# A change to a kernel

A Trainium2 kernel in raw Bass. Each change is traced through the code before it is run; then its result is given, and at the end why.

## The inputs

From the reference program:

~~~python
D_MODEL = 1024
BATCH = 1
SEQ = 256
DEPTH = 1
DEC_BATCH = 8
DEC_SEQ = 1
PAST_LEN = 2048
PAGE_SIZE = 128
POOL_WIDTH = D_MODEL // 2
POOL_GROUPS = 4
POOL_GROUP_DIM = POOL_WIDTH // POOL_GROUPS
POOL_WINDOWS = (2, 4, 8, 16)
POOL_HIST = max(POOL_WINDOWS) - 1
MLSTM_WIDTH = D_MODEL - POOL_WIDTH
MLSTM_HEADS = 4
HEAD_DIM = MLSTM_WIDTH // MLSTM_HEADS
CHUNK = 128
MIX_WIDTH = POOL_WIDTH + MLSTM_WIDTH
IN_COLS = POOL_WIDTH + 4 * MLSTM_WIDTH + 2 * MLSTM_HEADS
N_EXPERTS = 32
TOP_K = 4
D_FF = D_MODEL
SWIGLU_ALPHA = 1.702
SWIGLU_LIMIT = 7.0
MOE_BLOCK = 128
PLE_DIM = 256
DN_ALPHA = (2 * DEPTH) ** 0.25
DN_BETA = (8 * DEPTH) ** -0.25
LN_EPS = 1e-5
F32 = jnp.float32
kernel_name = 'hybrid_pool_mlstm_moe_deepnorm_step'
_drawn_inputs = setup_inputs
def setup_inputs(seed: int = 0) -> dict:
    key = jax.random.key(seed)
    ks = jax.random.split(key, 27)
    def nrm(k, shape, s):
        return s * jax.random.normal(k, shape, F32)
    H, dh = MLSTM_HEADS, HEAD_DIM
    return {
        'x_prompt': nrm(ks[0], (BATCH, SEQ, D_MODEL), 1.0),
        'x_sample': nrm(ks[1], (DEC_BATCH, DEC_SEQ, D_MODEL), 1.0),
        'state_pool': nrm(ks[2], (DEPTH, DEC_BATCH, POOL_HIST, POOL_WIDTH), 1.0),
        'state_mlstm_C': nrm(ks[3], (DEPTH, DEC_BATCH, H, dh, dh), 0.1),
        'state_mlstm_n': nrm(ks[4], (DEPTH, DEC_BATCH, H, dh), 0.1),
        'state_mlstm_m': nrm(ks[5], (DEPTH, DEC_BATCH, H), 0.5),
        'p_prompt': nrm(ks[6], (DEPTH, BATCH, SEQ, PLE_DIM), 1.0),
        'p_sample': nrm(ks[7], (DEPTH, DEC_BATCH, DEC_SEQ, PLE_DIM), 1.0),
        'w_in': nrm(ks[8], (DEPTH, D_MODEL, IN_COLS), D_MODEL ** -0.5),
        'b_i': nrm(ks[9], (DEPTH, H), 0.1),
        'b_f': jax.random.uniform(ks[10], (DEPTH, H), F32, 3.0, 6.0),
        'w_pool': nrm(ks[11], (DEPTH, POOL_GROUPS, POOL_GROUP_DIM, POOL_GROUP_DIM), POOL_GROUP_DIM ** -0.5),
        'pool_scale': 1.0 + nrm(ks[12], (DEPTH, POOL_WIDTH), 0.1),
        'mh_g': 1.0 + nrm(ks[13], (DEPTH, MLSTM_WIDTH), 0.1),
        'w_out': nrm(ks[14], (DEPTH, MIX_WIDTH, D_MODEL), DN_BETA * MIX_WIDTH ** -0.5),
        'ln1_g': 1.0 + nrm(ks[15], (DEPTH, D_MODEL), 0.1),
        'ln1_b': nrm(ks[16], (DEPTH, D_MODEL), 0.02),
        'w_router': nrm(ks[17], (DEPTH, D_MODEL, N_EXPERTS), D_MODEL ** -0.5),
        'b_router': nrm(ks[18], (DEPTH, N_EXPERTS), 0.01),
        'w_mlp1': nrm(ks[19], (DEPTH, N_EXPERTS, D_MODEL, 2 * D_FF), D_MODEL ** -0.5),
        'b_mlp1': nrm(ks[20], (DEPTH, N_EXPERTS, 2 * D_FF), 0.02),
        'w_mlp2': nrm(ks[21], (DEPTH, N_EXPERTS, D_FF, D_MODEL), DN_BETA * D_FF ** -0.5),
        'b_mlp2': nrm(ks[22], (DEPTH, N_EXPERTS, D_MODEL), 0.02),
        'ln2_g': 1.0 + nrm(ks[23], (DEPTH, D_MODEL), 0.1),
        'ln2_b': nrm(ks[24], (DEPTH, D_MODEL), 0.02),
        'w_ple': nrm(ks[25], (DEPTH, PLE_DIM, D_MODEL), DN_BETA * PLE_DIM ** -0.5),
        'w_ple_gate': nrm(ks[26], (DEPTH, D_MODEL, D_MODEL), D_MODEL ** -0.5),
    }
def setup_inputs(seed=0):
    import zlib
    import numpy as np
    out = dict(_drawn_inputs(seed))
    spreads = {}
    factors = {'b_router': 3.347, 'b_mlp1': 8.0, 'b_mlp2': 6.29, 'ln2_b': 2.974}
    for name, (base, spread) in spreads.items():
        noise = np.random.default_rng([zlib.crc32(name.encode()), seed]).standard_normal(out[name].shape)
        drawn = base * np.exp(spread * noise) if base else spread * noise
        out[name] = __import__('jax').numpy.asarray(drawn.astype(out[name].dtype))
    for name, factor in factors.items():
        out[name] = (out[name] * factor).astype(out[name].dtype)
    return out
~~~

## The kernel

This version passes the check below. Parts that the changes do not touch are left out, as marked.

~~~python
from contextlib import ExitStack
import numpy as np
import concourse.bass as bass
from concourse import mybir
F32 = mybir.dt.float32
BF16 = mybir.dt.bfloat16
I32 = mybir.dt.int32
U32 = mybir.dt.uint32
ALU = mybir.AluOpType
ACT = mybir.ActivationFunctionType
AX = mybir.AxisListType
P = 128
D = 1024
KD = D // P
SEQ = 256
SAMPLES = 8
TOK = SEQ + SAMPLES
# ... lines 18 to 24 left out
EXPERTS = 32
# ... lines 26 to 28 left out
BLOCK = 64
PASSES = -(-TOK // BLOCK)
STEP = 4
TABLE = PASSES * EXPERTS + 2 * STEP
# ... lines 33 to 35 left out
PADS = 8 - 4
ALPHA = 2.0 ** 0.25
EPS = 1e-5
# ... lines 39 to 45 stand in the diff
LAST_PAIRS = (2, 3)
COLUMNS_IN = (0, 512, 1024, 1536, 2048)
T_U, T_Q, T_K, T_V, T_O = range(0, 20, 4)
TILES = 20
ORDER = (0, 2, 1)
C_ID, C_CAUSAL, C_BEFORE, C_ONES, C_SLOT = 0, 128, 256, 384, 512
C_EXP = C_SLOT + BLOCK
C_HIST = C_EXP + EXPERTS
C_CNT = C_HIST + 4 * SAMPLES
C_LIM = C_CNT + 4 * 16
C_BLK = C_LIM + 4
C_EPS = C_BLK + PASSES
# ... lines 58 to 61 left out
C_END = C_PLACE + TABLE
# ... lines 63 to 84 left out
def build(nc, consts, x_prompt, x_sample, state_pool, state_C, state_n, state_m, p_prompt, p_sample,
# ... lines 86 to 89 left out
    with ExitStack() as ctx:
# ... lines 91 to 93 left out
        def sem(name):
            if name not in sems:
                sems[name] = ctx.enter_context(nc.semaphore(name))
            return sems[name]
        ctx.enter_context(nc.allow_non_contiguous_dma(reason="gate columns and small states"))
        ring = sb("ring", [P, SLOTS, SLOT])
        cst = sb("cst", [P, C_END])
# ... lines 101 to 103 left out
        proj = sb("proj", [P, TILES, TOK])
# ... lines 105 to 112 left out
        ln1_row = pool_side[:, 0:D]
# ... lines 114 to 122 left out
        bank = [ctx.enter_context(nc.psum_tensor(f"bank{b}", [P, 512], F32)) for b in range(8)]
# ... lines 124 to 135 left out
        xtok = xreg[:, 0:3 * D].rearrange("p (c d) -> p c d", c=3)
# ... lines 137 to 168 left out
        stack4 = cst[:, C_BEFORE + 2 * EXPERTS:C_BEFORE + 3 * EXPERTS]
# ... lines 170 to 194 left out
        SMALL_OUTS = 8
# ... lines 196 to 205 left out
        off = [0]
        def part(n):
            off[0] += n
            return moe[:, off[0] - n:off[0]]
        late.append(part(SLOT))
        pos_table = part(3 * TABLE).rearrange("p (c n) -> p c n", c=3)
        gate_table = part(3 * GTABLE).rearrange("p (c n) -> p c n", c=3)
        onehot = part(3 * BLOCK).rearrange("p (c s) -> p c s", c=3)
        xgT = part(512).rearrange("p (q h s) -> p q h s", q=4, h=2)
        assert off[0] <= T_O * TOK
        Cfin = xgT.rearrange("p q h s -> p (q h s)").rearrange("p (h d) -> p h d", h=HEADS)
        routing_at = off[0]
        padded = part(3 * (EXPERTS + PADS)).rearrange("p (c e) -> p c e", c=3)
        logits = padded[:, :, 0:EXPERTS]
        others = part(EXPERTS + PADS)
        row_term = part(3 * EXPERTS).rearrange("p (c e) -> p c e", c=3)
        weight = part(3 * EXPERTS).rearrange("p (c e) -> p c e", c=3)
        top = part(3 * 8).rearrange("p (c k) -> p c k", c=3)
        peak = part(3)
        idx4 = part(4)
        gsum = part(4)
        gate_sum = part(6).rearrange("p (c k) -> p c k", c=3)
        logit_parts = part(P + SAMPLES + P)
        LOGIT_PARTS = {0: logit_parts[:, 0:P], 2: logit_parts[:, P:P + SAMPLES], 1: logit_parts[:, P + SAMPLES:]}
        places = part(3 * 2 * EXPERTS).rearrange("p (c r e) -> p c r e", c=3, r=2)
        assert off[0] <= TILES * TOK
        off[0] = routing_at
        glu = part(256)
        lin = part(256)
        sig = part(256)
        act_out = part(512)
        assert off[0] <= TILES * TOK
        part_high = moe[0:SAMPLES, routing_at:routing_at + D // 2].bitcast(BF16)
        part_mid = moe[0:SAMPLES, routing_at + D // 2:routing_at + D].bitcast(BF16)
        sample_row = ring[0:SAMPLES, 3, 0:D]
        early_wple = lnreg[:, 0:2 * D].rearrange("p (k n) -> p k n", k=2)
# ... lines 242 to 244 left out
        hotT = mix_flat[:, 512:512 + 2 * TOK].rearrange("p (b t) -> p b t", b=2)
        combine_in = mix_flat[:, 0:512 + 2 * TOK]
        embedded_rows = mix_flat[:, 1088:1088 + D]
        embedded_samples = hist_mix[:, 768:1024]
        aT = wpool[:, :, :]
        sample_parts = xtok[0:3 * 32, 2, :].bitcast(BF16)[:, 0:D]
        xg_of_fours = hist_mix[:, 0:512].rearrange("p (x a) -> p a x", a=4)
        sample_sum = hist_mix[:, 512:768]
        onehot16 = sb("onehot16", [3 * 32, BLOCK], BF16)[:, :]
        sel = sb("sel", [3 * EXPERTS, 2, P], BF16)
        place_parts = sb("place_parts", [2 * EXPERTS, TOK], BF16)[:, :]
        far_row = place_parts[0:1, 0:3 * EXPERTS]
        extra = sb("extra", [P, 1], I32)
        wrout = sb("wrout", [P, KD, EXPERTS])
        x1T = xT
        total = xT[:, :, :].rearrange("p k n -> p (k n)")[:, 0:2 * D].rearrange("p (c d) -> p c d", c=2)
# ... lines 261 to 295 left out
        LAST_LOGITS = bank[0][:, 256:256 + P]
# ... lines 297 to 307 left out
        before = [2 if s < 4 else 1 if s < 10 else 0 for s in range(SLOTS)]
        @block.sync
        def _(sp):
            for c in (0, 1, 2):
                t0, n = CHUNKS[c]
                src = x_prompt[0, t0:t0 + n, :] if c < 2 else x_sample[:, 0, :]
                sp.dma_start(xtok[0:n, c, :], src).then_inc(sem(f"x_in{c}"), 16)
# ... lines 315 to 327 left out
            sp.dma_start(cst[:, C_ID + P:C_END], consts[:, C_ID + P:C_END]).then_inc(sem("cst_in"), 16)
# ... lines 329 to 379 left out
            def load_late(u):
                sp.dma_start(late[u], unit_weights(EXPERTS - 2 * STEP, u)).then_inc(sem("late_in"), 16)
# ... lines 382 to 387 left out
            for c in range(2):
                sp.dma_start(xtok[:, c, :], x_prompt[0, c * P:(c + 1) * P, :]).then_inc(sem("x_again"), 16)
            sp.wait_ge(sem("rest_cleared"), 1)
            sp.dma_start(xtok[0:SAMPLES, 2, :], x_sample[:, 0, :]).then_inc(sem("x_again"), 16)
# ... lines 392 to 414 left out
            for n in range(SLOTS, UNITS * STEP, 2):
                sp.wait_ge(sem("units_used"), n - SLOTS + 2)
                load_next(n)
            def load_body(e, done, closing=0):
                for n in range(0, UNITS * STEP, 4):
                    j, u = divmod(n, UNITS)
                    if closing == 1 and j == 0 and u == 0:
# ... lines 422 to 424 left out
                    elif closing == 2 and j in LAST_PAIRS:
# ... lines 426 to 429 left out
                        sp.wait_ge(sem("units_used"), done + (n - SLOTS + 4))
                        sp.dma_start(quad_place(slot_of(n)), quad_weights(e + j, u)).then_inc(sem(f"slot{slot_of(n)}"), 16)
            bodies = EXPERTS // STEP
# ... lines 433 to 439 stand in the diff
                    load_body(last - STEP, b * (EXPERTS * UNITS) - 2 * STEP * UNITS)
                    load_body(last, b * (EXPERTS * UNITS) - STEP * UNITS)
                    with sp.Fori(0, bodies - 2) as i:
                        load_body(i * STEP, b * (EXPERTS * UNITS) + i * (STEP * UNITS))
            sp.nop()
            used = npass * (EXPERTS * UNITS)
            load_body(last - STEP, used - 2 * STEP * UNITS, 1)
            load_body(last, used - STEP * UNITS, 2)
# ... lines 448 to 461 left out
            for i, src in enumerate((ln2_g, ln2_b)):
                sp.dma_start(ring[:, 15, D * i:D * i + D], src.partition_broadcast(P).rearrange("p o d -> p (o d)"))\
# ... lines 464 to 474 left out
            sp.wait_ge(sem("small_out"), 16 * SMALL_OUTS)
        @block.tensor
        def _(pe):
# ... lines 478 to 638 left out
            pe.wait_ge(sem("wsum_ready"), 2)
# ... lines 640 to 647 left out
            def turn_quarter(quarter):
                pe.wait_ge(sem("rows_summed"), 5 + quarter)
                if quarter:
                    pe.wait_ge(sem("x1T_done"), 4)
                for k in range(2):
                    kk = 4 + 2 * quarter + k
                    last = pe.transpose(QUARTERS[quarter][:, k * P:k * P + P], xtok[:, 1, kk * P:(kk + 1) * P], ident)
                last.then_inc(sem("x1T_ps"), 1)
            def mix(c, banks, ks, halves=(0, 1)):
                t0, n = CHUNKS[c]
                for half in halves:
# ... lines 659 to 662 left out
                    if ks[-1] == KD - 1:
                        last.then_inc(sem("mix_ps"), 1)
            def turn_rows(c, half, ready):
                n = CHUNKS[c][1]
                pe.wait_ge(sem("rows_summed"), ready)
                b, at = TURNED[c][half]
                for k in range(4 if c < 2 else KD):
                    kk = 4 * half + k
                    width = n if c == 2 else P
                    last = pe.transpose(b[:, at + k * width:at + k * width + n],
                                        xtok[0:n, c, kk * P:(kk + 1) * P], ident[0:n, 0:n])
# ... lines 674 to 682 left out
            def router_early():
                pe.wait_ge(sem("x1T_done"), 4)
                for k in range(4):
                    last = pe.matmul(logits_bank[1][32 * k:32 * k + EXPERTS, 0:P], wrout[:, k, :], x1T[:, k, P:2 * P],
# ... lines 687 to 696 stand in the diff
                                     wrout[:, k, :].unsqueeze(1).to_broadcast([P, 4, EXPERTS]), start=False, stop=(k == KD - 1))
                if ks[-1] == KD - 1:
                    last.then_inc(sem("logits_ps"), 1)
            def logit_rows(i):
# ... lines 701 to 703 left out
                pe.matmul(logits_bank[c][0:n, P:P + EXPERTS], LOGIT_PARTS[c], stack4, start=True, stop=True)\
# ... lines 705 to 733 left out
            last.then_inc(sem("pT_ps"), 1)
# ... lines 735 to 746 left out
            pe.wait_ge(sem("wsum_ready"), 2)
# ... lines 748 to 754 left out
            pe.wait_ge(sem("mask_ready"), 1)
            pe.matmul(FIRST_PLACES[0], ones16[0:1, :], far_row[:, 0:EXPERTS], start=True, stop=False)
            pe.matmul(FIRST_PLACES[0], before16, mask[:, 0, :], start=False, stop=True).then_inc(sem("pos_ps"), 1)
            mix(1, second, range(6, KD), (1,))
            def keep_dense(times):
                for _ in range(times):
                    pe.matmul(bank[1][:, 0:P], ident, ident, start=True, stop=True)
            def early_embedding(half, ks):
                for k in ks:
                    last = pe.matmul(EMBED_BANKS[1][half][:, :], early_pT[:, k, 0:P],
                                     early_wple[:, k, 512 * half:512 * half + 512], start=(k == 0), stop=(k == 1))
                if ks[-1] == 1:
                    last.then_inc(sem("ple_ps"), 1)
# ... lines 768 to 773 left out
            def count_places(a):
                m = CHUNKS[a][1]
                pe.matmul(FIRST_PLACES[1], (before16 if a == 1 else ones16)[0:m, :], mask[0:m, a, :], start=False, stop=False)
                return pe.matmul(bank[3][:, 3 * EXPERTS:4 * EXPERTS], ones16[0:m, :], mask[0:m, a, :],
                                 start=False, stop=(a == 1))
            def gather_part(c, part_):
                m = CHUNKS[c][1]
                for h in range(2):
                    at = 512 * h + 256 * part_
                    last = pe.matmul(GATHER_PARTS[part_][BLOCK * h:BLOCK * (h + 1), :], onehot[0:m, c, 0:BLOCK],
                                     xtok[0:m, c, at:at + 256], start=(c == 0), stop=(c == 1))
                return last
            router_early()
            pe.wait_ge(sem("mask_ready"), 2)
            pe.wait_ge(sem("mix2_done"), 4)
            pe.wait_ge(sem("onehot_ready"), 2)
            pe.matmul(FIRST_PLACES[2], ones16[0:1, :], far_row[:, 0:EXPERTS], start=True, stop=False)
            pe.matmul(FIRST_PLACES[2], ones16, mask[:, 0, :], start=False, stop=False)
# ... lines 792 to 799 stand in the diff
            count_places(2)
            pe.wait_ge(sem("ln1_ready"), 4)
# ... lines 802 to 813 stand in the diff
                        if c < 2:
                            where, rows_ = onehot[0:m, c, 0:BLOCK], xtok[0:m, c, 512 * h:512 * h + 512]
                        else:
# ... lines 817 to 819 left out
            def turn_places():
                pe.wait_ge(sem("passes_ready"), 1)
# ... lines 822 to 824 left out
                last.then_inc(sem("pos_ps"), 1)
            def spread_places(parity):
                pe.matmul(bank[5][:, 0:TOK], sel[0:2 * EXPERTS, parity, :], place_parts, start=True, stop=True)\
                  .then_inc(sem("hotT_ps"), 1)
            def combine(c, buffer, banks=(bank[7], bank[4])):
                if c < 2:
                    for h in range(2):
                        half = slice(BLOCK * h, BLOCK * (h + 1))
                        last = pe.matmul(banks[h][:, :], hotT[half, buffer, c * P:(c + 1) * P], eout[half, :],
                                         start=True, stop=True)
                else:
                    for q in range(4):
                        for h in range(2):
                            half = slice(BLOCK * h, BLOCK * (h + 1))
                            last = pe.matmul(banks[h][32 * q:32 * q + SAMPLES, 0:P], hotT[half, buffer, SEQ:TOK],
# ... lines 840 to 845 left out
            def landed(u, i4, closing, opening):
                s = slot_of(u)
                if opening:
                    if u % 2 == 0:
                        pe.wait_ge(sem(f"slot{s}"), 16 * (before[s] + landings(u)))
                elif closing == 2 and u // UNITS in LAST_PAIRS:
                    if u % 4 == 2:
                        seen = STEP * UNITS // SLOTS + sum(slot_of(v) == s for v in range(UNITS * LAST_PAIRS[0], u + 1))
                        pe.wait_ge(sem(f"slot{s}"), 16 * (before[s] + seen))
                    elif u % 4 == 0:
                        pe.wait_ge(sem(f"slot{s}"), i4 * 12 + 16 * (before[s] + landings(u) - (s == slot_of(0))))
                elif u % 4 == 0:
                    missing = 1 if closing and s == slot_of(0) else 0
                    pe.wait_ge(sem(f"slot{s}"), i4 * 12 + 16 * (before[s] + landings(u) - missing))
            def first_columns(rows_, t, q):
# ... lines 861 to 870 stand in the diff
                        pe.matmul(first_bank(t, q), sel[:, j % 2, 0:BLOCK],
                                  first_columns(bias_parts[:, 0:2 * FF], t, q), start=True, stop=False)
                def product(k, rows_, q):
# ... lines 874 to 877 left out
                for k in range(KD):
# ... lines 879 to 882 left out
                    if closing == 1 and j == 0 and k < len(late):
                        pe.wait_ge(sem("late_in"), 16 * len(late))
                        rows_ = late[k]
                    elif closing == 1 and j == 0 and k == len(late):
# ... lines 887 to 893 stand in the diff
                        product(k, rows_, 1).then_inc(sem("units_used"), 1)
                    elif k == KD - 2:
                        product(k, ring[:, s, :], 0)
                    else:
# ... lines 898 to 924 stand in the diff
                    pe.wait_ge(sem("onehot_ready"), n * 3 + 6)
                    gather(n + 1)
                    pe.wait_ge(sem("hotT_done"), n + 1)
                    spread_places((j + 1) % 2)
                if final_one:
                    for _ in range(2):
                        pe.matmul(bank[2][:, 0:384], ident, xtok[:, 0, 0:384], start=True, stop=True)
# ... lines 932 to 936 left out
                if not final_one:
# ... lines 938 to 944 left out
                for k in range(8):
                    u = UNITS * j + 8 + k // 2
                    s = slot_of(u)
                    if k % 2 == 0:
                        landed(u, i4, closing, opening)
# ... lines 950 to 960 left out
            gather_part(1, 1).then_inc(sem("gathered"), 1)
            keep_dense(2)
            pe.wait_ge(sem("xg_copied"), 2)
# ... lines 964 to 976 stand in the diff
            pe.wait_ge(sem("p_in"), 48)
            pe.wait_ge(sem("h_read"), npass * (2 * EXPERTS) + 1)
            pe.wait_ge(sem("xgT_done"), npass * (EXPERTS * KD))
            for k in range(2):
                last = pe.transpose(P_BANK[:, k * P:(k + 1) * P], ring[:, 5, k * P:(k + 1) * P], ident)
            last.then_inc(sem("pT_ps"), 1)
            pe.wait_ge(sem("out_done"), npass * EXPERTS + 1)
            done = npass * (3 * EXPERTS)
            pe.wait_ge(sem("comb_read"), done + 1)
            pe.wait_ge(sem("hotT_done"), npass * EXPERTS)
            combine(0, (STEP - 1) % 2, LAST_BANKS[0])
            combine(2, (STEP - 1) % 2, LAST_BANKS[2])
            pe.wait_ge(sem("xg_copied"), npass * EXPERTS + 1)
            combine(1, (STEP - 1) % 2, LAST_BANKS[1])
# ... lines 991 to 1033 left out
            pe.wait_ge(sem("ple_done"), 5)
# ... lines 1035 to 1045 left out
        def _(dve):
            counts = {}
            def step(ins, name="dve_chain"):
                counts[name] = counts.get(name, 0) + 1
                ins.then_inc(sem(name), 1)
                dve.wait_ge(sem(name), counts[name])
            TT = dve.tensor_tensor
            TS = dve.tensor_scalar
            STT = dve.scalar_tensor_tensor
# ... lines 1055 to 1069 left out
            def more(ins, name="dve_chain"):
                counts[name] = counts.get(name, 0) + 1
                ins.then_inc(sem(name), 1)
# ... lines 1073 to 1185 left out
            dve.engine_nop().then_inc(sem("vtok_done"), 1)
# ... lines 1187 to 1195 left out
            dve.wait_ge(sem("dve_chain"), counts["dve_chain"])
            dve.engine_nop().then_inc(sem("num_done"), 1)
# ... lines 1198 to 1201 left out
            def head(c, num, dsum):
# ... lines 1203 to 1209 left out
                dve.wait_ge(sem("dve_chain"), counts["dve_chain"])
                for h in range(HEADS):
                    more(dve.bn_aggr(h_mv[:, h, :], h_bn[:, h, :]), "h_mv_ready")
                dve.wait_ge(sem("h_mv_ready"), counts["h_mv_ready"])
# ... lines 1214 to 1229 left out
            dve.memset(xtok[:, 2, 0:D // 2], 0.0).then_inc(sem("rest_cleared"), 1)
# ... lines 1231 to 1236 left out
            dve.wait_ge(sem("dve_chain"), counts["dve_chain"])
# ... lines 1238 to 1241 left out
            dve.wait_ge(sem("dve_chain"), counts["dve_chain"])
            dve.engine_nop().then_inc(sem("num_done"), 1)
# ... lines 1244 to 1248 left out
            dve.wait_ge(sem("dve_chain"), counts["dve_chain"])
# ... lines 1250 to 1277 left out
            def moments(c, name):
                n = CHUNKS[c][1]
                width = 24 if c == 1 else 12
                dve.wait_ge(sem("dve_chain"), counts["dve_chain"])
# ... lines 1282 to 1297 left out
            def route(i):
# ... lines 1299 to 1307 left out
                dve.wait_ge(sem("dve_chain"), counts["dve_chain"])
# ... lines 1309 to 1315 left out
            def peak_of(i):
                c = ORDER[i]
                n = CHUNKS[c][1]
                more(TS(peak[0:n, c:c + 1], top[0:n, c, PADS:PADS + 1], -1.0, None, ALU.mult), "top_ready")
            def gates_of(i):
                c = ORDER[i]
                n = CHUNKS[c][1]
                dve.wait_ge(sem("top_exp"), i + 1)
                step(dve.tensor_tensor_reduce(weight[0:n, c, :], weight[0:n, c, :], mask[0:n, c, :], 1.0, 0.0, ALU.mult,
                                              ALU.add, gate_sum[0:n, c, 0:1]))
                step(dve.reciprocal(gate_sum[0:n, c, 1:2], gate_sum[0:n, c, 0:1]), "gate4_ready")
# ... lines 1327 to 1351 left out
            dve.wait_ge(sem("pos_ps"), 1)
# ... lines 1353 to 1362 left out
            dve.wait_ge(sem("pos_ps"), 3)
# ... lines 1364 to 1366 left out
            def one_hot(n, parity):
# ... lines 1368 to 1370 left out
                TT(onehot16, cst[0:3 * 32, C_SLOT:C_SLOT + BLOCK],
                   pos_table[0:3 * 32, 2, bass.ds(n, 1)].to_broadcast([3 * 32, BLOCK]), ALU.is_equal)\
                  .then_inc(sem("onehot_ready"), 1)
                dve.tensor_copy(sel[:, parity, :], cst[0:3 * EXPERTS, bass.ds(n + C_SEL, 1)]
                                .to_broadcast([3 * EXPERTS, P])).then_inc(sem("onehot_ready"), 1)
            def hot_turned(n, parity):
                dve.wait_ge(sem("hotT_ps"), n + 1)
                TS(hotT[:, parity, :], bank[5][:, 0:TOK], cst[:, bass.ds(n + C_PLACE, 1)], None, ALU.is_equal)\
                  .then_inc(sem("hotT_done"), 1)
            def turned(n):
                dve.wait_ge(sem("xgT_ps"), n + 1)
                for k in range(KD):
                    q, h = k % 4, k // 4
                    TS(xgT[:, q, h, :], bank[6][:, :].rearrange("p (q h s) -> p q h s", q=4, h=2)[:, q, h, :],
                       ln1_rows_of_fours[:, 0, 4 * h + q:4 * h + q + 1], ln1_rows_of_fours[:, 1, 4 * h + q:4 * h + q + 1],
                       ALU.mult, ALU.add).then_inc(sem("xgT_done"), 1)
            def accumulate(c, n, ins_bank):
                if c < 2:
                    for h in range(2):
                        s = slice(512 * h, 512 * h + 512)
                        ins = STT(total[:, c, s], ins_bank[h][:, :], gate_table[:, c, bass.ds(n, 1)], total[:, c, s],
                                  ALU.mult, ALU.add)
                else:
                    for h in range(2):
                        s = slice(P * h, P * h + P)
# ... lines 1396 to 1403 stand in the diff
                dve.wait_ge(sem("out_done"), n + 1)
                if j == 0:
                    dve.wait_ge(sem("sample_moved"), 5)
                if not final_one:
# ... lines 1408 to 1413 stand in the diff
                    if q == 0:
                        dve.wait_ge(sem("first_half"), n + 1)
                    else:
                        dve.wait_ge(sem("units_used"), n * UNITS + 8)
                    hb = bank[q][:, :].rearrange("p (f two) -> p two f", two=2)
                    dve.wait_ge(sem("act_ready"), n * 2 + q)
                    TS(glu, hb[:, 0, :], LIMIT, None, ALU.min).then_inc(sem("halves_ready"), 1)
                    TS(lin, hb[:, 1, :], LIMIT, -LIMIT, ALU.min, ALU.max).then_inc(sem("halves_ready"), 1)
                    dve.wait_ge(sem("halves_ready"), n * 4 + 2 * q + 2)
                    STT(lin, lin, 1.0, glu, ALU.add, ALU.mult).then_inc(sem("h_read"), 1)
                    dve.wait_ge(sem("h_read"), n * 2 + q + 2)
                    dve.wait_ge(sem("sig_ready"), n * 2 + q + 1)
                    TT(act_out.rearrange("p (a q x) -> p q x a", a=4, q=2)[:, q], lin.rearrange("p (x a) -> p x a", a=4),
                       sig.rearrange("p (x a) -> p x a", a=4), ALU.mult).then_inc(sem("act_ready"), 1)
                if not final_one:
                    hot_turned(n + 1, (j + 1) % 2)
                    turned(n + 1)
                dve.wait_ge(sem("comb_read"), n * 3 + 4)
            dve.wait_ge(sem("dve_chain"), counts["dve_chain"])
            dve.engine_nop().then_inc(sem("h_read"), 1)
# ... lines 1434 to 1477 stand in the diff
                expert(npass * EXPERTS - STEP + j, j, j == STEP - 1)
            done = npass * (3 * EXPERTS)
            def last_sum(c):
                for half in range(2):
                    s = slice(512 * half, 512 * half + 512)
                    step(STT(total[:, c, s], LAST_BANKS[c][half][:, :], gate_table[:, c, bass.ds(npass * EXPERTS, 1)],
                             total[:, c, s], ALU.mult, ALU.add))
                    half_stats(c, half, total[:, c, s])
                dve.engine_nop().then_inc(sem("comb_read"), 1)
            def normalise(i, c):
# ... lines 1488 to 1490 left out
                for s in (slice(0, 512), slice(512, 1024)):
                    x = final(c, n)[:, s]
                    z = x if c < 2 else sample_row[:, s]
                    more(TS(x, z, row_mv[c][0:n, 0:1], row_rstd[c][0:n, :], ALU.subtract, ALU.mult), "ln2_ready")
            def affine(i, c):
# ... lines 1496 to 1501 left out
                step(TT(x, x, ring[0:n, 15, 0:D], ALU.mult))
                step(TT(x, x, ring[0:n, 15, D:2 * D], ALU.add))
            def output(c, s, sig, embedded, rows=None):
# ... lines 1505 to 1507 left out
                dve.wait_ge(sem("ple_done"), embedded)
# ... lines 1509 to 1520 left out
            dve.wait_ge(sem("sample_moved"), 11)
# ... lines 1522 to 1534 left out
        def _(act):
# ... lines 1536 to 1555 left out
            act.copy(gate_parts, bank[6][:, 0:TOK]).then_inc(sem("gates_done"), 1)
            act.wait_ge(sem("gates_ps"), 2)
            act.wait_ge(sem("gate_in"), 48)
            act.activation(gates[:, :], bank[6][0:2 * HEADS, 0:TOK], ACT.Identity, bias=gbias).then_inc(sem("gates_done"), 1)
# ... lines 1560 to 1637 left out
            def ln1_rows(i, c, turned):
                n = CHUNKS[c][1]
                act.wait_ge(sem("ln1_scale"), i + 1 if c != 1 else i + 2)
                act.wait_ge(sem("x1T_ps"), turned)
# ... lines 1642 to 1647 left out
            def turned_rows(c, half, count):
                t0, n = CHUNKS[c]
                b, at = TURNED[c][half]
                ks, width = (4, P) if c < 2 else (KD, n)
# ... lines 1652 to 1660 left out
            def parts_out(i):
                c = ORDER[i]
                act.wait_ge(sem("part_ps"), i + 1)
                act.copy(LOGIT_PARTS[c], logits_bank[c][:, 0:CHUNKS[c][1]]).then_inc(sem("part_done"), 1)
# ... lines 1665 to 1670 left out
            act.wait_ge(sem("pT_ps"), 1)
# ... lines 1672 to 1692 left out
            act.wait_ge(sem("pos_ps"), 2)
# ... lines 1694 to 1705 left out
            def embedded_early(half):
                act.wait_ge(sem("ple_ps"), half + 1)
                act.copy(embedded_rows[:, 512 * half:512 * half + 512], EMBED_BANKS[1][half][:, :]).then_inc(sem("ple_done"), 1)
            def expert(n, j, final_one=False):
                for q in range(2):
                    act.wait_ge(sem("halves_ready"), n * 4 + 2 * q + 1)
                    act.activation(sig, glu, ACT.Sigmoid, scale=SIG).then_inc(sem("sig_ready"), 1)
                if not final_one:
                    act.wait_ge(sem("gathered"), n + 3)
                    act.copy(hist_mix[:, 0:512], bank[2][:, :]).then_inc(sem("xg_copied"), 1)
                act.wait_ge(sem("aT_ps"), n + 1)
                act.copy(aT, bank[3][:, :].rearrange("p (m s) -> p m s", m=4)).then_inc(sem("aT_done"), 1)
                act.wait_ge(sem("units_used"), n * UNITS + UNITS)
                act.copy(eout, bank[4][:, :]).then_inc(sem("out_done"), 1)
# ... lines 1720 to 1727 left out
            act.wait_ge(sem("gates_table"), 2)
            for q in range(1, 4):
                act.copy(gate_table[32 * q:32 * q + SAMPLES, 2, :], gate_table[0:SAMPLES, 2, :])\
                   .then_inc(sem("sample_moved"), 1)
            act.wait_ge(sem("sample_begun"), 4)
            act.copy(part_high, xtok[0:SAMPLES, 2, :]).then_inc(sem("part_cast"), 1)
# ... lines 1734 to 1739 stand in the diff
            act.copy(sample_parts[32:32 + SAMPLES, :], part_mid).then_inc(sem("sample_moved"), 1)
# ... lines 1741 to 1759 stand in the diff
            act.wait_ge(sem("pT_ps"), 2)
            act.copy(pT, P_BANK.rearrange("p (k t) -> p k t", k=2)).then_inc(sem("pT_done"), 1)
            act.activation(warm, eps, ACT.Sqrt)
# ... lines 1763 to 1766 left out
            def turned_x2(i, c, ks):
                t0, n = CHUNKS[c]
                for k in ks:
# ... lines 1770 to 1774 left out
            def embedded():
                for half in range(2):
                    act.wait_ge(sem("ple_ps"), 4 + half)
                    act.copy(ring[:, 0, 512 * half:512 * half + 512], EMBED_BANKS[0][half][:, :]).then_inc(sem("ple_done"), 1)
# ... lines 1779 to 1787 left out
            act.wait_ge(sem("comb_read"), npass * (3 * EXPERTS) + 3)
# ... lines 1789 to 1791 left out
                   .then_inc(sem("sample_moved"), 1)
# ... lines 1793 to 1797 left out
            for q in range(4):
                act.copy(ring[0:SAMPLES, 2, 256 * q:256 * q + 256], embedded_samples[32 * q:32 * q + SAMPLES, :])\
                   .then_inc(sem("ple_done"), 1)
# ... lines 1801 to 1807 left out
        def _(pool):
            chain = [0]
            def step(ins):
                chain[0] += 1
                ins.then_inc(sem("pool_chain"), 1)
                pool.wait_ge(sem("pool_chain"), chain[0])
# ... lines 1814 to 1817 left out
            for g, w in enumerate(WINDOWS):
# ... lines 1819 to 1839 left out
                pool.engine_nop().then_inc(sem("z_ready"), 1)
# ... lines 1841 to 1848 left out
            pool.engine_nop().then_inc(sem("scq_parts"), 1)
            pool.wait_ge(sem("wrout_in"), 96)
            pool.wait_ge(sem("hist_done"), 1)
            step(pool.tensor_tensor(wbeta, wrout[:, :, :],
                                    ln1_cols[:, 1, :].unsqueeze(2).to_broadcast([P, KD, EXPERTS]), ALU.mult))
            step(pool.tensor_tensor(wrout[:, :, :], wrout[:, :, :],
                                    ln1_cols[:, 0, :].unsqueeze(2).to_broadcast([P, KD, EXPERTS]), ALU.mult))
            pool.engine_nop().then_inc(sem("wr_ready"), 1)
            pool.wait_ge(sem("sbc_done"), 1)
            by_states(Cst, Cst, scol[:, 0, :].unsqueeze(2).to_broadcast([P, STATES, HD]), ALU.mult)
            pool.wait_ge(sem("sbc_done"), 2)
            pool.wait_ge(sem("kb_in"), 16)
            by_states(kb, kb, scol[:, 1, :].unsqueeze(2).to_broadcast([P, STATES, HD]), ALU.mult)
            by_states(Cst, Cst, kb, ALU.add)
            pool.engine_nop().then_inc(sem("Cnew_done"), 1)
            pool.wait_ge(sem("cfin_done"), 3)
            pool.dma_start(pool_sample[0, :, HIST - 1, :], urow[HIST:HIST + SAMPLES, :]).then_inc(sem("small_out"), 16)
            pool.dma_start(C_prompt[0, 0].rearrange("h v k -> v h k"), Cfin).then_inc(sem("small_out"), 16)
            pool.dma_start(n_prompt[0, 0], ncol_out[:, :]).then_inc(sem("small_out"), 16)
            pool.dma_start(m_prompt[0].rearrange("b h -> h b"), m2).then_inc(sem("small_out"), 16)
            pool.wait_ge(sem("srow_ready"), 3)
            pool.dma_start(n_sample[0].rearrange("b h k -> (b h) k"), srow[:, SN, :]).then_inc(sem("small_out"), 16)
            pool.dma_start(m_sample.rearrange("o b h -> (b h) o"), s_col[S_M]).then_inc(sem("small_out"), 16)
            pool.dma_start(pool_sample[0, :, 0:HIST - 1, :], state_pool[0, :, 1:HIST, :]).then_inc(sem("small_out"), 16)
            pool.dma_start(pool_prompt[0, 0], urow[0:HIST, :]).then_inc(sem("small_out"), 16)
            step(pool.memset(gate_table, 0.0))
            step(pool.memset(gate_table[:, :, 0:1], ALPHA))
            pool.engine_nop().then_inc(sem("gates_table"), 1)
            pool.wait_ge(sem("mix_ps"), 3)
# ... lines 1878 to 1887 stand in the diff
                .then_inc(sem("ln1_scale"), 1)
            for i, c in enumerate(ORDER):
                n = CHUNKS[c][1]
                table = gate_table[0:n, c, 1:1 + PASSES * EXPERTS].rearrange("p (b e) -> p b e", b=PASSES)
                pool.wait_ge(sem("gate4_ready"), i + 1)
                step(pool.tensor_scalar(table, weight[0:n, c, :].unsqueeze(1).to_broadcast([n, PASSES, EXPERTS]),
                                        gate_sum[0:n, c, 1:2], None, ALU.mult))
            pool.engine_nop().then_inc(sem("gates_table"), 1)
            rows_ = xtok[0:SAMPLES, 2, :]
            pool.wait_ge(sem("sample_begun"), 4)
            pool.wait_ge(sem("gathered"), 2)
            pool.wait_ge(sem("part_cast"), 1)
            pool.tensor_tensor(rows_, rows_, part_high, ALU.subtract).then_inc(sem("part_rest"), 1)
            pool.wait_ge(sem("part_cast"), 2)
            pool.tensor_tensor(sample_parts[64:64 + SAMPLES, :], rows_, part_mid, ALU.subtract).then_inc(sem("part_rest"), 1)
            pool.wait_ge(sem("total_ready"), 2)
# ... lines 1904 to 1908 left out
OUTPUTS = [(1, SEQ, D), (SAMPLES, 1, D), (1, 1, HIST, 4 * P), (1, 1, HEADS, HD, HD), (1, 1, HEADS, HD), (1, 1, HEADS),
# ... lines 1910 to 1923 left out
~~~

## The check

Each version is built for the chip and then run in the instruction-level simulator with its race detector on. The run must end, and the outputs must be finite and agree with the reference within bounds. A version can fail by a data race, a semaphore race, a deadlock, NaN or inf, wrong values, a read of memory that it has not written, or a refusal by the build. The simulator fills memory that was never written with NaN and refuses most reads of bytes that still belong to an earlier tile.

## Change 1, to the kernel above

~~~diff
--- before.py
+++ after.py
@@ -39,7 +39,6 @@
 LIMIT = 7.0
 SIG = 1.702
 SLOTS = 16
-COMBINE_AT = ((1, 3, 5), (3, 5, 6))
 SLOT = 2048
 UNITS = 12
 FIRST = 4
@@ -433,7 +432,7 @@
             last = (bodies - 1) * STEP
             with sp.Fori(1, bodies - 2) as i:
                 load_body(i * STEP, i * (STEP * UNITS))
-            sp.wait_ge(sem("passes_ready"), 1)
+            sp.wait_ge(sem("passes_ready"), 2)
             npass = sp.value_load(extra[0:1, 0:1], min_val=0, max_val=PASSES - 1) + 1
             with sp.If(npass > 1):
                 with sp.Fori(1, npass) as b:
@@ -687,10 +686,10 @@
                                      start=True, stop=True)
                 last.then_inc(sem("part_ps"), 1)
             def router_late(ks, done):
-                if ks[0] == 4:
+                if ks == ():
                     pe.wait_ge(sem("part_done"), 3)
-                    pe.matmul(LAST_LOGITS.rearrange("p (r e) -> p r e", r=4), LOGIT_PARTS[1],
-                              stack4.unsqueeze(1).to_broadcast([P, 4, EXPERTS]), start=True, stop=False)
+                    return pe.matmul(LAST_LOGITS.rearrange("p (r e) -> p r e", r=4), LOGIT_PARTS[1],
+                                     stack4.unsqueeze(1).to_broadcast([P, 4, EXPERTS]), start=True, stop=False)
                 pe.wait_ge(sem("x1T_done"), done)
                 for k in ks:
                     last = pe.matmul(LAST_LOGITS.rearrange("p (r e) -> p r e", r=4), x1T[:, k, P:2 * P],
@@ -792,8 +791,9 @@
             pe.matmul(FIRST_PLACES[2], before16[0:SAMPLES, :], mask[0:SAMPLES, 2, :], start=False, stop=True)\
               .then_inc(sem("pos_ps"), 1)
             turn_quarter(0)
+            router_late((), 4)
+            turn_quarter(1)
             router_late((4, 5), 5)
-            turn_quarter(1)
             router_late((6, 7), 6)
             pe.matmul(FIRST_PLACES[1], ones16[0:1, :], far_row[:, 0:EXPERTS], start=True, stop=False)
             count_places(0)
@@ -802,12 +802,11 @@
             pe.wait_ge(sem("onehot_ready"), 2)
             gather_part(0, 0)
             gather_part(0, 1)
+            pe.wait_ge(sem("mask_ready"), 3)
+            count_places(1).then_inc(sem("pos_ps"), 1)
             pe.wait_ge(sem("early_hot"), 3)
             gather_part(2, 0)
             gather_part(2, 1)
-            pe.wait_ge(sem("mask_ready"), 3)
-            count_places(1).then_inc(sem("pos_ps"), 1)
-            keep_dense(1)
             def gather(n):
                 for c, (_, m) in enumerate(CHUNKS):
                     for h in range(2):
@@ -861,10 +860,9 @@
                 return rows_.rearrange("p (x t i) -> p t x i", t=2, i=8)[:, t, BLOCK * q:BLOCK * (q + 1), :]
             def first_bank(t, q):
                 return bank[q][BLOCK * t:BLOCK * (t + 1), :].rearrange("p (x i) -> p x i", i=8)
-            def expert(n, j, closing=0, opening=False):
+            def expert(n, j, closing=0, opening=False, middle=False):
                 i4 = n - j
                 final_one = closing == 2 and j == STEP - 1
-                first_one = opening and j == 0
                 pe.wait_ge(sem("h_read"), n * 2 + 1)
                 for t in range(2):
                     for q in range(2):
@@ -887,7 +885,7 @@
                         pe.wait_ge(sem(f"slot{s}"), 16 * (before[s] + 1))
                     else:
                         landed(u, i4, closing, opening)
-                    if k == COMBINE_AT[first_one][2]:
+                    if k == 5:
                         pe.wait_ge(sem("comb_read"), n * 3 + 3)
                     if k < KD - 2:
                         product(k, rows_, 0)
@@ -898,27 +896,27 @@
                         product(k, ring[:, s, :], 0).then_inc(sem("first_half"), 1)
                         for back in (1, 0):
                             product(k - back, ring[:, s - back, :], 1).then_inc(sem("units_used"), 1)
-                    if opening and j == 0 and k == 2:
+                    if opening and j == 0 and k == 4:
                         pe.wait_ge(sem("places_split"), 1)
                         spread_places(0)
-                    if opening and j in (1, 2) and k in (1, 3):
-                        if (j, k) == (1, 1):
+                    if middle and j < 2 and k in (1, 3):
+                        if (j, k) == (0, 1):
                             pe.wait_ge(sem("ple_in"), 16)
-                        early_embedding(j - 1, (k // 2,))
-                    if k == COMBINE_AT[first_one][0]:
+                        early_embedding(j, (k // 2,))
+                    if k == 1:
                         pe.wait_ge(sem("out_done"), n + 1)
                         pe.wait_ge(sem("comb_read"), n * 3 + 1)
                         combine(0, (j + 1) % 2)
-                    elif k == COMBINE_AT[first_one][1]:
+                    elif k == 3:
                         pe.wait_ge(sem("comb_read"), n * 3 + 2)
                         combine(1, (j + 1) % 2)
-                    elif k == COMBINE_AT[first_one][2]:
+                    elif k == 5:
                         combine(2, (j + 1) % 2)
-                        if opening and j == 3:
-                            pe.wait_ge(sem("hotT_done"), 4)
+                        if middle and j == 2:
+                            pe.wait_ge(sem("hotT_done"), n + 1)
                             early_samples()
-                if opening and j > 0:
-                    pe.wait_ge(sem("ple_done"), j)
+                if middle and j < 3:
+                    pe.wait_ge(sem("ple_done"), j + 1)
                 if not final_one:
                     if j == 0:
                         pe.wait_ge(sem("sample_moved"), 7)
@@ -964,13 +962,15 @@
             turn_gathered()
             turn_places()
             pe.wait_ge(sem("ln1_in"), 48)
-            pe.wait_ge(sem("passes_ready"), 1)
-            npass = pe.value_load(extra[0:1, 0:1], min_val=0, max_val=PASSES - 1) + 1
             for j in range(STEP):
                 expert(j, j, opening=True)
-            with pe.Fori(STEP, npass * EXPERTS - 2 * STEP, STEP) as n:
+            pe.wait_ge(sem("passes_ready"), 2)
+            npass = pe.value_load(extra[0:1, 0:1], min_val=0, max_val=PASSES - 1) + 1
+            with pe.Fori(STEP, npass * EXPERTS - 3 * STEP, STEP) as n:
                 for j in range(STEP):
                     expert(n + j, j)
+            for j in range(STEP):
+                expert(npass * EXPERTS - 3 * STEP + j, j, middle=True)
             for closing in (1, 2):
                 for j in range(STEP):
                     expert(npass * EXPERTS + (closing - 3) * STEP + j, j, closing)
@@ -1396,8 +1396,11 @@
                         ins = STT(sample_sum[:, s], ins_bank[h][:, 0:P], gate_table[:, 2, bass.ds(n, 1)], sample_sum[:, s],
                                   ALU.mult, ALU.add)
                 ins.then_inc(sem("comb_read"), 1)
-            def expert(n, j, final_one=False):
+            def expert(n, j, final_one=False, first_one=False):
                 for c in range(2):
+                    if first_one and c == 1:
+                        begin_sum(total[:, 1, :], 1, "total_ready")
+                        split_places()
                     dve.wait_ge(sem("comb_ps"), n * 3 + 1 + c)
                     accumulate(c, n, (bank[7], bank[4]))
                 dve.wait_ge(sem("gathered"), n + 2)
@@ -1408,6 +1411,9 @@
                     one_hot(n + 1, (j + 1) % 2)
                 dve.wait_ge(sem("comb_ps"), n * 3 + 3)
                 accumulate(2, n, (bank[7], bank[4]))
+                if first_one:
+                    hot_turned(0, 0)
+                    count_passes()
                 if j == 0:
                     dve.wait_ge(sem("sample_moved"), 7)
                 for q in range(2):
@@ -1434,44 +1440,51 @@
             dve.engine_nop().then_inc(sem("comb_read"), 1)
             more(dve.tensor_copy(places, first.unsqueeze(2).to_broadcast([P, 3, 2, EXPERTS])))
             step(dve.tensor_reduce(gsum[:, 0:1], bank[3][:, 3 * EXPERTS:4 * EXPERTS], AX.X, ALU.max))
-            step(TS(idx4, cst[:, C_LIM:C_LIM + 4], gsum[:, 0:1], None, ALU.is_lt))
-            step(dve.tensor_reduce(gsum[:, 1:2], idx4, AX.X, ALU.add))
             dve.wait_ge(sem("dve_chain"), counts["dve_chain"])
-            step(dve.tensor_copy(extra[:, :], gsum[:, 1:2]), "passes_ready")
+            dve.engine_nop().then_inc(sem("passes_ready"), 1)
             def begin_sum(dst, c, name):
                 n = CHUNKS[c][1]
                 step(STT(dst, xtok[0:n, c, :], ALPHA, ln1_row[0:n, :], ALU.mult, ALU.mult), name)
-            for i in range(3):
-                peak_of(i)
-            dve.wait_ge(sem("small_out"), 16 * SMALL_OUTS)
-            turned(0)
-            dve.wait_ge(sem("pos_ps"), 4)
-            step(dve.tensor_copy(place_parts, bank[3][0:2 * EXPERTS, 0:TOK]))
-            lower = slice(EXPERTS, 2 * EXPERTS)
-            step(TT(place_parts[lower, :], bank[3][lower, 0:TOK], place_parts[lower, :], ALU.subtract), "places_split")
-            for i in range(3):
-                gates_of(i)
             def further_places(c):
                 more(TT(pos_table[:, c, EXPERTS:PASSES * EXPERTS].rearrange("p (b e) -> p b e", b=PASSES - 1),
                         first[:, c, :].unsqueeze(1).to_broadcast([P, PASSES - 1, EXPERTS]),
                         cst[:, C_BLK + 1:C_BLK + PASSES].unsqueeze(2).to_broadcast([P, PASSES - 1, EXPERTS]), ALU.add))
+            def begin_samples(qs):
+                for q in qs:
+                    groups = [a.rearrange("b (h q j) -> b q h j", h=2, q=4)[:, q] for a in (xtok[0:SAMPLES, 2, :], ln1_row[0:SAMPLES, :])]
+                    more(STT(sample_sum[32 * q:32 * q + SAMPLES, :].rearrange("b (h j) -> b h j", h=2), groups[0], ALPHA,
+                             groups[1], ALU.mult, ALU.mult), "sample_begun")
+            for i in range(3):
+                peak_of(i)
             further_places(2)
             dve.wait_ge(sem("dve_chain"), counts["dve_chain"])
+            dve.wait_ge(sem("small_out"), 16 * SMALL_OUTS)
+            turned(0)
+            for i in range(3):
+                gates_of(i)
             dve.wait_ge(sem("ln1_in"), 16)
             dve.wait_ge(sem("sum_cleared"), 1)
-            for q in range(4):
-                groups = [a.rearrange("b (h q j) -> b q h j", h=2, q=4)[:, q] for a in (xtok[0:SAMPLES, 2, :], ln1_row[0:SAMPLES, :])]
-                more(STT(sample_sum[32 * q:32 * q + SAMPLES, :].rearrange("b (h j) -> b h j", h=2), groups[0], ALPHA,
-                         groups[1], ALU.mult, ALU.mult), "sample_begun")
-            for c in range(2):
-                begin_sum(total[:, c, :], c, "total_ready")
-                further_places(c)
-            hot_turned(0, 0)
-            dve.wait_ge(sem("dve_chain"), counts["dve_chain"])
-            dve.wait_ge(sem("passes_ready"), 1)
+            begin_samples(range(4))
+            begin_sum(total[:, 0, :], 0, "total_ready")
+            dve.wait_ge(sem("gates_table"), 1)
+            def split_places():
+                dve.wait_ge(sem("pos_ps"), 4)
+                step(dve.tensor_copy(place_parts, bank[3][0:2 * EXPERTS, 0:TOK]))
+                lower = slice(EXPERTS, 2 * EXPERTS)
+                step(TT(place_parts[lower, :], bank[3][lower, 0:TOK], place_parts[lower, :], ALU.subtract), "places_split")
+            def count_passes():
+                step(TS(idx4, cst[:, C_LIM:C_LIM + 4], gsum[:, 0:1], None, ALU.is_lt))
+                step(dve.tensor_reduce(gsum[:, 1:2], idx4, AX.X, ALU.add))
+                for c in range(2):
+                    further_places(c)
+                dve.wait_ge(sem("dve_chain"), counts["dve_chain"])
+                step(dve.tensor_copy(extra[:, :], gsum[:, 1:2]))
+                dve.engine_nop().then_inc(sem("passes_ready"), 1)
+            for j in range(STEP):
+                expert(j, j, first_one=(j == 0))
+            dve.wait_ge(sem("passes_ready"), 2)
             npass = dve.value_load(extra[0:1, 0:1], min_val=0, max_val=PASSES - 1) + 1
-            dve.wait_ge(sem("gates_table"), 1)
-            with dve.Fori(0, npass * EXPERTS - STEP, STEP) as n:
+            with dve.Fori(STEP, npass * EXPERTS - STEP, STEP) as n:
                 for j in range(STEP):
                     expert(n + j, j)
             for j in range(STEP):
@@ -1734,6 +1747,7 @@
             for q in range(1, 3):
                 act.copy(pos_table[32 * q:32 * q + SAMPLES, 2, :], pos_table[0:SAMPLES, 2, :])\
                    .then_inc(sem("sample_moved"), 1)
+            act.wait_ge(sem("pos_ps"), 4)
             act.wait_ge(sem("part_rest"), 1)
             act.copy(part_mid, xtok[0:SAMPLES, 2, :]).then_inc(sem("part_cast"), 1)
             act.wait_ge(sem("part_cast"), 2)
@@ -1741,19 +1755,21 @@
             act.wait_ge(sem("part_rest"), 2)
             act.copy(sample_parts[0:SAMPLES, :], part_high).then_inc(sem("sample_moved"), 1)
             act.wait_ge(sem("sample_moved"), 7)
-            act.wait_ge(sem("passes_ready"), 1)
+            for j in range(STEP):
+                expert(j, j)
+            act.wait_ge(sem("passes_ready"), 2)
             npass = act.value_load(extra[0:1, 0:1], min_val=0, max_val=PASSES - 1) + 1
-            for j in range(STEP):
-                if j in (1, 2):
-                    embedded_early(j - 1)
-                elif j == 3:
+            with act.Fori(STEP, npass * EXPERTS - 3 * STEP, STEP) as n:
+                for j in range(STEP):
+                    expert(n + j, j)
+            for j in range(2 * STEP):
+                if j < 2:
+                    embedded_early(j)
+                elif j == 2:
                     act.wait_ge(sem("ple_ps"), 3)
                     act.copy(embedded_samples, EMBED_BANKS[2][0][:, 0:256]).then_inc(sem("ple_done"), 1)
                     act.dma_start(late[1], unit_weights(EXPERTS - 2 * STEP, 1)).then_inc(sem("late_in"), 16)
-                expert(j, j)
-            with act.Fori(STEP, npass * EXPERTS - STEP, STEP) as n:
-                for j in range(STEP):
-                    expert(n + j, j)
+                expert(npass * EXPERTS - 3 * STEP + j, j % STEP)
             for j in range(STEP):
                 expert(npass * EXPERTS - STEP + j, j, j == STEP - 1)
             pT = ring[:, 5, 768:768 + 2 * P].rearrange("p (k n) -> p k n", k=2)
@@ -1878,10 +1894,6 @@
             step(pool.memset(combine_in, 0.0))
             for half in range(2):
                 step(pool.memset(hotT[BLOCK * half:BLOCK * half + 1, 1, :], 1.0))
-            pool.wait_ge(sem("pT_ps"), 1)
-            pool.wait_ge(sem("wsum_ready"), 2)
-            pool.wait_ge(sem("rows_summed"), 3)
-            step(pool.memset(sample_sum, 0.0))
             pool.engine_nop().then_inc(sem("sum_cleared"), 1)
             pool.wait_ge(sem("ln1_scale"), 3)
             pool.tensor_scalar(ln1_shift[1], row_mv[1][:, 0:1], row_rstd[1], -1.0, ALU.mult, ALU.mult)\
~~~

### Trace

1. Hunks in order.
- `COMBINE_AT` is removed; the combine points become k = 1, 3, 5.
- SP waits `passes_ready` at 2 instead of 1 before loading `extra`.
- PE `router_late(())` opens the `LAST_LOGITS` group (bank 0) before `turn_quarter(1)`.
- `count_places(1)` (bank 3, `pos_ps`) moves ahead of `gather_part(2, ...)`, and one `keep_dense` goes.
- PE `expert` gains `middle`: `spread_places(0)` moves to k == 4, and the embedding work moves to body npass*32-12. Four experts run before `npass` is loaded.
- DVE `expert` gains `first_one`; inside it run `begin_sum`, `split_places`, `hot_turned(0, 0)` and `count_passes`.
- DVE preamble: `passes_ready` 1 becomes a nop, and the `idx4`, `gsum` and `extra` work moves into `count_passes`, which gives `passes_ready` 2.
- ACT waits `pos_ps` 4 before `part_mid`; its experts are re-blocked.
- Pool loses `memset(sample_sum, 0.0)` and three waits.

2. Router order. `if ks == (): pe.wait_ge(sem("part_done"), 3)` opens the group with `start=True`; (4, 5) and (6, 7) follow with `start=False`. Previously `turn_quarter(1)` also sat inside the open group, after (4, 5). Does the earlier opening let a transpose clear bits that matter? The group was already open across that same call, so the set of writes inside it only gains k = 4, 5 after the transpose instead of before. `part_done` 3 needs the third `part_ps`, given by `router_early()`, issued earlier on PE. That closes the wait.

3. Does expert 0 form a cycle between PE and DVE?
- PE k = 1 needs `out_done` 1 and `comb_read` 1 (the DVE nop) and gives `comb_ps` 1.
- DVE accumulates chunk 0 (`comb_read` 2), then runs `begin_sum` and `split_places`, which needs `pos_ps` 4 from `turn_places`, issued before the experts.
- `turn_places` needs `passes_ready` 1, the early nop after `places` is copied.
- PE k = 3 needs `comb_read` 2; k = 4 needs `places_split` 1; k = 5 needs `comb_read` 3, after `comb_ps` 2.
- DVE then takes `comb_ps` 3 and `hotT_ps` 1, both given by then.

No cycle appears. The `aT` transposes into bank 3 come after the k = 4 wait, so both of `split_places`'s reads of bank 3 precede them.

4. Trip counts with npass = 1. PE: 0..3, Fori(4, 20, 4) gives 4..19, middle 20..23, closing 24..27 and 28..31. ACT: 0..3, 4..19, eight from 20 to 27, then 28..31. DVE: 0..3, Fori(4, 28), then 28..31. All three cover 32 experts. SP's first pass of loads, up to the last two bodies, precedes its `passes_ready` 2 wait, so expert 0 is not starved by it.

5. `sample_sum` without its memset. `begin_samples` writes rows 32q to 32q+7 only, while `accumulate(2, ...)` reads all 128 rows of `hist_mix[:, 512:768]`. Was the rest written earlier? The earlier uses of those columns are left out, so this stays open. The used rows are written before they are read.

6. Space shared by the routing scratch and the sample parts. The printed `part` calls after `routing_at` give these offsets:
- padded 0..107, others 108..143, row_term 144..239, weight 240..335
- top 336..359, peak 360..362, idx4 363..366, gsum 367..370
- gate_sum 371..376, logit_parts 377..640, places 641..832

`part_high = moe[0:SAMPLES, routing_at:routing_at + D // 2].bitcast(BF16)` is offsets 0..511 on rows 0..7. `part_mid` is 512..1023. So `part_high` covers `idx4` and `gsum` on rows 0..7, and `part_mid` covers `places`. The new ACT wait `pos_ps` 4 protects `places` from `part_mid`. Is there an equivalent for `idx4` and `gsum`?

7. Lifetimes. `gsum[:, 0:1]` is written by the `tensor_reduce` of bank 3 before `passes_ready` 1. Next, `begin_samples(range(4))` brings `sample_begun` to 4, and ACT does `act.wait_ge(sem("sample_begun"), 4)`, `act.copy(part_high, xtok[0:SAMPLES, 2, :])`. Only later, in expert 0 after `accumulate(2, ...)`, does DVE run `TS(idx4, cst[:, C_LIM:C_LIM + 4], gsum[:, 0:1], None, ALU.is_lt)`. In the old code both `idx4` and `gsum` were finished before `sample_begun`.

DVE's j == 0 wait on `sample_moved` 5 comes before that point. Its five increments are three gate copies and two `pos_table` copies, the latter after the `part_high` copy on ACT, whose queue the Trainium skill's PSUM page calls strict FIFO. So by then row 0 of `gsum[:, 0:1]` holds two bf16 sample values. `extra[0:1, 0:1]`, the cell that every `value_load` reads, derives from that row. With activation-sized values the count may still come out at the right pass number, so this half need not show.

8. The opposite direction. `count_passes` writes `idx4` (offsets 363..366) and `gsum[:, 1:2]` (368) on all partitions, rows 0..7 included. Readers of those `part_high` bytes:
- Pool `tensor_tensor(rows_, rows_, part_high, ALU.subtract)`, giving `part_rest` 1
- ACT `act.copy(sample_parts[0:SAMPLES, :], part_high)`, after `part_rest` 2, giving a later `sample_moved`

Does DVE wait for either before `count_passes`? Its sample wait there is 5, reached before `part_mid` begins; the 7 wait stands below: `if first_one: hot_turned(0, 0); count_passes()` and then `if j == 0: dve.wait_ge(sem("sample_moved"), 7)`. PE's `comb_ps` 3 and `hotT_ps` 1 do not carry it either: PE waits `sample_moved` 7 only after the k loop, and combine(2) is inside it at k = 5. `out_done` 1 and `gathered` 2 also precede the ACT read: Pool's own first subtract waits `gathered` 2, and ACT's expert 0 copies come after its own `sample_moved` 7 wait. No printed semaphore orders the DVE writes with these reads.

9. Consequence. If the DVE write lands first, sample rows 0..7 get 0/1 float patterns in bf16 columns 726..733 of the high part, which reaches the gathered sample tokens. If it lands last, the data survive. Either way the accesses to rows 0..7 are unordered, on two engine pairs (DVE with Pool, DVE with ACT).

10. Other moved reads. `peak`, `weight` and `gate_sum` are consumed before `sample_begun` or before ACT's `gates_table` 2 wait, so `part_high` does not harm them. `glu` and `lin` are written only after `sample_moved` 7. These close.

11. Ranking. The unordered overlap of `idx4`/`gsum` with `part_high` rests on printed offsets and is met in expert 0. The corrupted pass count and sample values come from the same overlap but depend on timing or value. The uncleared `sample_sum` rows are only an open point. The forecast is a data race in SBUF during the first expert, with wrong values as the second possibility.

Verdict before the run: it fails with a data race (chance of passing: 6 in 100).

### Result

The version failed with a data race.

~~~text
RaceCondition: Single-core race (core 0)
WRITE(proj) without proper synchronization with prior op READ(proj) which is Activation instruction #91, but this WRITE is only synchronized with Activation instructions through #88.
Prior Instruction I-6058 : ACT TensorCopy wait:S[part_rest]>=2 out=[dt.bfloat16@xreg_set+4096:[[6160, 8], [1, 1024]]] in=[dt.bfloat16@proj_set+7526:[[10560, 8], [1, 1024]]]  update:S[sample_moved]++1
Current Instruction I-4661 : DVE TensorScalarPtr out=[dt.float32@proj_set+4126:[[5280, 128], [1, 4]]] in=[dt.float32@cst_set+704:[[1084, 128], [1, 4]], dt.float32@proj_set+4130:[[5280, 128], [1, 1]]] op0=AluOpType.is_lt reverse0=False op1=AluOpType.bypass reverse1=False apply_transpose=False is_tensor_scalar_addr=False is_scalar_tensor_tensor=False is_tensor_tensor_scan=False negate_second_output=False  update:S[dve_chain]++1
~~~

## Trying a fix

Steps 7 and 8 found it: DVE I-4661 writes `idx4` at proj_set+4126, element 363 past `part_high`, which ACT I-6058 reads from 7526 / 2 = 3763. The count must use this scratch before `sample_begun`; waiting alone would leave row 0 of `gsum` overwritten.

~~~diff
--- before.py
+++ after.py
@@ -1459,4 +1459,7 @@
             further_places(2)
             dve.wait_ge(sem("dve_chain"), counts["dve_chain"])
+            step(TS(idx4, cst[:, C_LIM:C_LIM + 4], gsum[:, 0:1], None, ALU.is_lt))
+            step(dve.tensor_reduce(gsum[:, 1:2], idx4, AX.X, ALU.add))
+            step(dve.tensor_copy(extra[:, :], gsum[:, 1:2]))
             dve.wait_ge(sem("small_out"), 16 * SMALL_OUTS)
             turned(0)
@@ -1474,10 +1477,7 @@
                 step(TT(place_parts[lower, :], bank[3][lower, 0:TOK], place_parts[lower, :], ALU.subtract), "places_split")
             def count_passes():
-                step(TS(idx4, cst[:, C_LIM:C_LIM + 4], gsum[:, 0:1], None, ALU.is_lt))
-                step(dve.tensor_reduce(gsum[:, 1:2], idx4, AX.X, ALU.add))
                 for c in range(2):
                     further_places(c)
                 dve.wait_ge(sem("dve_chain"), counts["dve_chain"])
-                step(dve.tensor_copy(extra[:, :], gsum[:, 1:2]))
                 dve.engine_nop().then_inc(sem("passes_ready"), 1)
             for j in range(STEP):
~~~

All uses of `idx4` and `gsum` now finish before `sample_begun` can release the `part_high` copy, and `extra` keeps the correct count outside that space. `passes_ready` still reaches 2 after `further_places`, and no new wait can form a cycle. The delayed loads and early experts remain. The main risk is a second fault hidden behind this one, likely in the embedding operands that now live until the middle body. Chance of passing: 77 in 100.

The patched version passed the check.

The run confirms that the race is gone, in the simulator only. The patch cures: each use of `idx4` and `gsum` now precedes `sample_begun`, and `extra` is separate storage. It gives up the late placing of three DVE steps; the waits for `passes_ready` 2 stay late. "The count must use this scratch before `sample_begun`" is too strong: scratch that shares no bytes with any buffer then in use would also remove this overlap.

## Why change 1 failed

The deciding rule is in the overview page of the Trainium skill: engines run in parallel and synchronize only through semaphores, and unsynced access to the same memory is a real hazard. Before the change, `idx4` and `gsum` were finished ahead of `sample_begun`, which ACT awaits before it writes `part_high`.

On a chip. A chip is exposed too. Moreover the ordered `part_high` copy overwrites `gsum[:, 0:1]` in rows 0..7 before its read. The numerical effect was not run.

The trace in hindsight. The forecast was right. Steps 6 to 8 decided it, and they hold: the printed offsets, then the `sample_moved` 5 wait against the later 7. The message confirms the DVE–ACT pair; it does not name the DVE–Pool pair of step 8, which rests on the same printed waits.

Step 9 counts only `idx4`; `gsum[:, 1:2]` would add columns 736..737. It also leaves out that Pool subtracts whatever `part_high` then holds: if the DVE write lands before that subtract, the later parts take up the difference, up to rounding. The parts stop matching when it lands between Pool's read and ACT's.

Step 7's second fault, `gsum` overwritten in row 0, is absent from the patched version, where `extra` is written from `gsum` before ACT may write `part_high`. Step 5's doubt about `sample_sum` is settled for the simulator: the patched version restores no memset and passes. Steps 2 and 5 lean partly on left-out lines: the earlier `part_ps` increments and what else wrote `hist_mix`.

To carry over. When a computation is moved later, list every buffer it reads or writes that shares bytes with another name, and check in offsets that a semaphore orders it against both that name's writers and its readers on other engines. Check also that no ordered write in between replaces a value that the moved code still reads.
